# A change to a kernel

A Trainium2 kernel in Tile. Each change is traced through the code before it is run; then its result is given, and at the end why.

## The inputs

From the reference program:

~~~python
D_MODEL = 2048
BATCH = 1
SEQ = 1024
DEPTH = 1
DEC_BATCH = 8
DEC_SEQ = 16
PAST_LEN = 1024
CHUNK = 64
Q_BLOCK = 128
HEAD_DIM = 128
SB_HEADS = 8
RET_HEADS = 8
SB_WIDTH = SB_HEADS * HEAD_DIM
RET_WIDTH = RET_HEADS * HEAD_DIM
MIX_WIDTH = SB_WIDTH + RET_WIDTH
IN_WIDTH = 4 * SB_WIDTH + 4 * RET_WIDTH
ROPE_BASE = 10000.0
EPS = 1e-6
kernel_name = "sandwich_hymba_stickbreak_retention_step"
_drawn_inputs = setup_inputs
def setup_inputs(seed: int = 0) -> dict:
    key = jax.random.key(seed)
    ks = jax.random.split(key, 11)
    f32 = jnp.float32
    nrm = jax.random.normal
    return {
        "x_prompt": nrm(ks[0], (BATCH, SEQ, D_MODEL), f32),
        "x_sample": nrm(ks[1], (DEC_BATCH, DEC_SEQ, D_MODEL), f32),
        "cache_sb_k": nrm(ks[2], (DEPTH, DEC_BATCH, PAST_LEN, SB_HEADS, HEAD_DIM), f32),
        "cache_sb_v": nrm(ks[3], (DEPTH, DEC_BATCH, PAST_LEN, SB_HEADS, HEAD_DIM), f32),
        "state_ret": nrm(ks[4], (DEPTH, DEC_BATCH, RET_HEADS, HEAD_DIM, HEAD_DIM), f32),
        "norm_pre": 1.0 + 0.05 * nrm(ks[5], (DEPTH, D_MODEL), f32),
        "w_in": nrm(ks[6], (DEPTH, D_MODEL, IN_WIDTH), f32) * (D_MODEL ** -0.5),
        "sb_head_norm": 1.0 + 0.05 * nrm(ks[7], (DEPTH, SB_WIDTH), f32),
        "ret_head_norm": 1.0 + 0.05 * nrm(ks[8], (DEPTH, RET_WIDTH), f32),
        "w_out": nrm(ks[9], (DEPTH, MIX_WIDTH, D_MODEL), f32) * (MIX_WIDTH ** -0.5),
        "norm_post": 1.0 + 0.05 * nrm(ks[10], (DEPTH, D_MODEL), f32),
    }
def setup_inputs(seed=0):
    import zlib
    import numpy as np
    out = dict(_drawn_inputs(seed))
    spreads = {}
    factors = {}
    for name, (base, spread) in spreads.items():
        noise = np.random.default_rng([zlib.crc32(name.encode()), seed]).standard_normal(out[name].shape)
        drawn = base * np.exp(spread * noise) if base else spread * noise
        out[name] = __import__('jax').numpy.asarray(drawn.astype(out[name].dtype))
    for name, factor in factors.items():
        out[name] = (out[name] * factor).astype(out[name].dtype)
    return out
~~~

## The kernel

This version passes the check below. Parts that the changes do not touch are left out, as marked.

~~~python
import math
from contextlib import ExitStack, nullcontext
import concourse.bass as bass
import concourse.tile as tile
from concourse import mybir
from concourse._compat import with_exitstack
from concourse.masks import make_identity
F32 = mybir.dt.float32
F32R = mybir.dt.float32r
AF = mybir.ActivationFunctionType
ALU = mybir.AluOpType
PSUM = bass.MemoryType.PSUM
DRAM = bass.MemoryType.DRAM
P = 128
D = 2048
KT = D // P
H = 8
NB = 8
DS = 16
PAST = 1024
PT = 8
NT = PT + 1
SAMPLE = PT
WQ = 4
# ... lines 25 to 27 left out
PRE_CUT = 8
PRE_G = 2
D_REST = 8
# ... lines 31 to 34 left out
L_STEP = (46, 46)
# ... lines 36 to 39 left out
D_DTO = 34
D_DTI = 30
D_DTR = 8
V_BUFS = 6
D_RET = (7, 6)
D_RO = (32, 30)
# ... lines 46 to 58 stand in the diff
@with_exitstack
def tile_hybrid_step(
    ctx: ExitStack,
    tc: tile.TileContext,
    x_prompt,
    x_sample,
# ... lines 65 to 85 left out
):
    nc = tc.nc
    GROUPS = (
        dict(tiles=(0, 1, 2, 3, SAMPLE), pieces=((0, 256), (256, 384))),
        dict(tiles=(4, 5, 6, 7), pieces=((0, 512),)),
    )
# ... lines 92 to 96 left out
    NMAX = GROUPS[0]["n"]
    xs_flat = x_sample.rearrange("b t d -> (b t) d")
    ys_flat = y_sample.rearrange("b t d -> (b t) d")
    def x_rows(t):
        return x_prompt[0, t * P : (t + 1) * P, :] if t < PT else xs_flat
    def y_rows(t):
        return y_prompt[0, t * P : (t + 1) * P, :] if t < PT else ys_flat
    const = ctx.enter_context(tc.tile_pool(name="const", bufs=1))
    scr = ctx.enter_context(tc.tile_pool(name="scr", bufs=1, space=DRAM))
    mp = ctx.enter_context(tc.tile_pool(name="mp", bufs=1))
    wp = ctx.enter_context(tc.tile_pool(name="wp", bufs=4))
    accp = ctx.enter_context(tc.tile_pool(name="accp", bufs=2, space=PSUM))
    ident = const.tile([P, P], F32, name="ident")
    make_identity(nc, ident)
    eps = const.tile([P, 1], F32, name="eps")
    nc.vector.memset(eps, EPS)
    dec = const.tile([P, H, 8], F32, name="dec")
    gains = const.tile([P, 2, H], F32, name="gains")
    NB_TOK = GROUPS[1]["n"]
    s_h = scr.tile([P, KT, NB_TOK], F32, name="s_h")
# ... lines 117 to 127 stand in the diff
    def inv_rms(pool, ssq, n, name):
        shape = list(ssq.shape)
        v = pool.tile(shape, F32, name=f"{name}v")
        r = pool.tile(shape, F32, name=f"{name}r")
        u = pool.tile(shape, F32, name=f"{name}u")
        nc.vector.tensor_scalar(v, ssq, 1.0 / n, EPS, ALU.mult, ALU.add)
        nc.scalar.activation(r, v, AF.Sqrt)
        nc.vector.reciprocal(r, r)
        nc.vector.tensor_tensor(u, r, r, ALU.mult)
        nc.vector.tensor_tensor(u, u, v, ALU.mult)
        nc.vector.tensor_scalar(u, u, -0.5, 1.5, ALU.mult, ALU.add)
        nc.vector.tensor_tensor(r, r, u, ALU.mult)
        return r
# ... lines 141 to 143 left out
    product = [None]
    AFTER = mybir.DependencyInfo(mybir.DependencyClass.NoSync, mybir.DependencyReason.DATA)
    def place(inst):
        if product[0] is not None:
            tc.add_manual_dep(inst.ins, product[0].ins.name, AFTER, reason="placed behind a product")
    class Job:
        def __init__(self, steps, after=0):
            self.steps, self.at, self.done = steps, clock[0] + after, False
            jobs.append(self)
    def tick():
        clock[0] += 1
        for job in jobs:
            if job.at <= clock[0]:
                wait = next(job.steps, None)
                jobs.remove(job)
                if wait is None:
                    job.done = True
                else:
                    job.at = clock[0] + wait
                    jobs.append(job)
                return
    def drain(job):
        while job is not None and not job.done:
            tick()
    def moving_part(pool, n, q):
        return [pool.tile([P, WQ, n], F32R, name=f"m{s}{q}", tag=f"m{s}{q}") for s in "hl"]
    def moving(pool, n):
        return [list(x) for x in zip(*(moving_part(pool, n, q) for q in range(KT // WQ)))]
    def load_block(main, k, at, src):
        q, j = divmod(k, WQ)
        for o, m, ap in src(k):
            place(nc.sync.dma_start(main[1][q][:, j, at + o : at + o + m].bitcast(F32), ap))
    def cut_part(main, q, at, n):
        for j in range(0, WQ, 2):
            hi, lo = (x[q][:, j : j + 2, at : at + n] for x in main)
            place(nc.scalar.activation(hi, lo.bitcast(F32), AF.Copy))
            nc.vector.tensor_tensor(lo, lo.bitcast(F32), hi.bitcast(F32), ALU.subtract)
    FULL = "rq rk rv rg ret q k v sg", "rq rk rg ret q k sg"
    order = {
        0: [(step, h) for h in range(H) for step in FULL[h % 2].split()],
        1: [
# ... lines 185 to 192 stand in the diff
    TOGETHER = {(0, "k", 7): ("sg",), (1, "rq", 0): ("rk", "rg", "k"), (1, "rg", 7): ("sg",)}
    REFILL = {
# ... lines 195 to 201 stand in the diff
    def column_load(name, k0, k, col, width):
        def load():
            wr = wp.tile([P, k, width], F32, name=name, tag="wr")
            rows = slice(k0 * P, (k0 + k) * P)
            last_load[0] = nc.sync.dma_start(
                wr, w_in[0, rows, col : col + width].rearrange("(k p) e -> p k e", p=P)
            )
            return wr
        return load
    def both_load(k, lo):
        def load():
            wr = wp.tile([P, 2, 2 * P], F32, name="wrx", tag="wr")
            both = w_in[0, k * P : (k + 1) * P, :].rearrange("p (c e) -> p c e", c=2)
            last_load[0] = nc.sync.dma_start(wr, both[:, :, lo : lo + 2 * P])
            return wr
        return load
    def panel_load(k, lo, width):
        def load():
            wr = wp.tile([P, width], F32, name="wr3", tag="wr")
            last_load[0] = nc.sync.dma_start(wr, w_out[0, k * P : (k + 1) * P, lo : lo + width])
# ... lines 222 to 227 stand in the diff
        if step in ("v", "rv"):
            return [column_load("wrn", 2 * w, 2, at, 2 * P) for w in range(KT // 2)]
        return [column_load("wr", w * WQ, WQ, at, P) for w in range(KT // WQ)]
    last_load = [None]
    to_load = []
    for gi in range(2):
        skip = []
        for step, h in order[gi][1 - gi :]:
            if step == "ret" or (step, h) in skip:
                continue
            group = (step,) + TOGETHER.get((gi, step, h), ())
            skip += [(other, h) for other in group[1:]]
            loads = [projection_loads(other, h) for other in group]
            if len(group) == 1:
                to_load += loads[0]
# ... lines 243 to 252 stand in the diff
        for w in part:
            wr = first[w]() if first else take_w()
            wh = wp.tile([P, WQ, P], F32R, name="wh", tag="wh")
            wl = wp.tile([P, WQ, P], F32R, name="wl", tag="wl")
            split(wh, wl, wr)
            yield w, wh, wl
    def products(mov, acc, pieces, w, wh, wl):
        hi, lo = mov
        for j in range(WQ):
            for n, (lhs, rhs) in enumerate(((wh, hi), (wh, lo), (wl, hi))):
                for a, (o, m) in zip(acc, pieces):
                    last = nc.tensor.matmul(
# ... lines 265 to 273 left out
    def acc_banks(pieces):
        return [accp.tile([P, 512], F32, name=f"acc{i}", tag=f"acc{i}") for i in range(len(pieces))]
    def project(pieces, mov):
        acc = acc_banks(pieces)
        for w, wh, wl in load_w():
# ... lines 279 to 282 left out
        for half in range(2):
# ... lines 284 to 291 left out
    def replace_operand(n, load):
        main = [[], []]
        def begin(q):
            for x, y in zip(main, moving_part(mp, NMAX, q)):
                x.append(y)
            load(main, q)
        run.update(after=main, load=begin, split=lambda q: cut_part(main, q, 0, n))
    def project_rows(g, mov, dst, off):
        hi, lo = mov
        nt = len(g["tiles"])
        banks = [
            accp.tile([P, 2, 2 * P], F32, name=f"accn{b}", tag=f"acc{b % 2}") for b in range((nt + 1) // 2)
        ]
# ... lines 305 to 325 left out
        for b, bank in enumerate(banks):
# ... lines 327 to 331 left out
        hi, lo = mov
        banks = [accp.tile([P, 512], F32, name=f"accx{t}", tag=f"acc{1 - t // 2}") for t in range(4)]
# ... lines 334 to 347 left out
    with ExitStack() as s1:
        tp = s1.enter_context(tc.tile_pool(name="tp", bufs=1))
        ep = s1.enter_context(tc.tile_pool(name="ep", bufs=1))
        def evac_split(acc, hi, lo, off=0):
# ... lines 352 to 373 left out
        ends = {"d": None}
        pair = {}
# ... lines 376 to 386 left out
        mov = moving(mp, NMAX)
        g0 = GROUPS[0]
        with tc.tile_pool(name="p0", bufs=2) as p0, tc.tile_pool(name="p0s", bufs=1) as p0s, tc.tile_pool(
            name="p0p", bufs=4, space=PSUM
        ) as p0p:
# ... lines 392 to 398 left out
                ssq = p0.tile([P, 1], F32, name="ssq", tag="ssq")
# ... lines 400 to 411 left out
            tiles = g0["tiles"]
# ... lines 413 to 456 left out
            def stage_rest():
                for i, t in enumerate(GROUPS[1]["tiles"]):
                    hs = p0s.tile([P, KT, P], F32, name="hs", tag="hs")
# ... lines 460 to 470 left out
            job = Job(stage_rest(), D_REST)
            first = first_inputs(g0, mov, list(zip(acc, g0["pieces"])))
            drain(job)
        kq = s1.enter_context(tc.tile_pool(name="kq", bufs=1))
        zp = s1.enter_context(tc.tile_pool(name="zp", bufs=1))
        op = s1.enter_context(tc.tile_pool(name="op", bufs=2))
        late = s1.enter_context(ExitStack())
        ip = late.enter_context(tc.tile_pool(name="ip", bufs=1))
# ... lines 479 to 485 stand in the diff
        parf = par.rearrange("p a c j t -> p a (c j t)")
        def turn_out(src, tag, q=nc.gpsimd):
            m = src.shape[1] // 32
            s = scr.tile([m, P, 32], F32, name=tag)
            most = 28 if q is nc.gpsimd else m
            for lo in range(0, m, most):
# ... lines 492 to 497 left out
        def turn_in(s, raw, q=nc.sync):
# ... lines 499 to 537 left out
            def done(self, i):
                sq = op.tile([P, P], F32, name="sq", tag="sq", bufs=1)
                nc.scalar.activation(sq, self.o[:, i, :], AF.Square, accum_out=self.ssq[:, i : i + 1])
            def finish(self, b, h, gates, gate, dst):
                rs = inv_rms(op, self.ssq, P, "o")
                nc.vector.tensor_tensor(
                    self.o, self.o, rs.unsqueeze(2).to_broadcast([P, self.nt, P]), ALU.mult
                )
                flat = self.o.rearrange("p k d -> p (k d)")
                s = turn_out(flat, f"s_o{b}_{h}_{self.nt}")
                yield D_TO[phase[0]]
                turn_in(s, flat)
                yield D_TI[phase[0]]
                while gate not in gates:
                    yield 3
                gT = gates[gate]
                n = self.nt * P
                for k in range(self.nt):
                    c = slice(k * P, (k + 1) * P)
                    blk = op.tile([P, P], F32, name="oT", tag="oT", bufs=1)
                    untangle(blk, flat[:, c])
                    nc.vector.scalar_tensor_tensor(
                        gT[:, c], blk, gains[:, b, h : h + 1], gT[:, c], ALU.mult, ALU.mult
                    )
                nc.gpsimd.dma_start(dst, gT[:, :n])
# ... lines 563 to 635 left out
        def decode(h, qs, rest):
# ... lines 637 to 648 left out
            def load(m):
                s, j, c = chunk(m)
                kc = ip.tile([P, 512], F32, name="kc", tag="kc", bufs=4)
                for i in range(4):
                    (nc.gpsimd if i < 2 else nc.sync).dma_start(
                        kc[32 * i : 32 * i + 32, :].rearrange("p (k d) -> p k d", d=32),
                        cache_k[0, 2 * c + j, s * 512 : (s + 1) * 512, h, 32 * i : 32 * i + 32].rearrange(
                            "(k p) d -> p k d", p=32
                        ),
                    )
                return kc
# ... lines 660 to 719 left out
            for k in range(0, 8, 2):
# ... lines 721 to 725 left out
                done = None
                for kk in (k, k + 1):
                    vc = values[kk]
                    for c in range(4):
# ... lines 730 to 735 left out
                        done = done or mm
            out = Out(1, "os")
            od = out.o[:, 0, :]
            nc.vector.tensor_copy(od, po[:, 2 * P : 3 * P])
            for j in range(2):
                nc.vector.scalar_tensor_tensor(
# ... lines 742 to 748 stand in the diff
            def scores(i, kind):
                bs = slice(i * P, (i + 1) * P)
                ps = psz.tile([P, 512], F32, name="rs", tag="z")
                nc.tensor.matmul(ps[:, :P], rk[:, bs], rq[:, bs], start=True, stop=True)
                sc = op.tile([P, P], F32, name="sc", tag="sc")
                nc.vector.tensor_tensor(sc, ps[:, :P], dT[:, kind, :], ALU.mult)
# ... lines 755 to 765 left out
                elif SAMPLE in g["tiles"]:
# ... lines 767 to 795 left out
            if SAMPLE in g["tiles"]:
# ... lines 797 to 833 left out
        def ret_branch(gi, g, h, ret):
            rq, rk = ret["rq"], ret["rk"]
            nt = len(g["tiles"])
# ... lines 837 to 840 left out
            raw = out.o.rearrange("p k d -> p (k d)")
# ... lines 842 to 844 left out
            untangle(rkn[:, :n], raw)
            rkn = rkn.rearrange("p (k d) -> p k d", d=P)
            if SAMPLE in g["tiles"]:
                nc.vector.tensor_scalar(rkn[:, 5, :], rkn[:, 4, :], dec[:, h, 5:6], None, ALU.mult)
                nc.vector.tensor_scalar(rkn[:, 4, :], rkn[:, 4, :], dec[:, h, 4:5], None, ALU.mult)
            nc.vector.tensor_scalar(rkn[:, :4, :], rkn[:, :4, :], dec[:, h, 1:2], None, ALU.mult)
# ... lines 851 to 857 stand in the diff
            kn = ip.tile([P, n], F32, name="kn", tag="kn") if gi else ep.tile([P, n], F32, name="kn", tag="rkn")
            nc.vector.transpose(kn[:, : 4 * P], kT)
            if ks is not None:
                nc.vector.transpose(kn[:, 4 * P :], ks)
            for i in range(4):
                q, ds = slice(32 * i, 32 * i + 32), slice(32 * i, 32 * i + 32)
# ... lines 864 to 875 left out
            out = yield from stick_breaking(tiles, h, q2, keys, rest)
            vn = rest["vn"]
            nc.scalar.dma_start(
                v_prompt[0, 0, tiles[0] * P : (tiles[0] + 4) * P, h, :].rearrange("(t p) d -> p t d", p=P),
                vn[:, off : off + 4, :],
            )
# ... lines 882 to 888 stand in the diff
            def __init__(self, gi, h, last):
                self.gi, self.h, self.last = gi, h, last
                self.rest, self.ret = {}, {}
                self.sb_job = self.ret_job = self.sg_acc = self.q2 = self.k2 = None
                self.g = GROUPS[gi]
                self.tiles = self.g["tiles"][:4]
# ... lines 895 to 898 left out
            def drain_last(self, kind):
                if self.last:
                    drain(getattr(self.last, kind + "_job"))
                    drain({"sb": self.last.rest, "ret": self.last.ret}[kind]["end"])
            def do_rq(self):
                if (self.gi, "rq", self.h) in TOGETHER:
                    banks = [accp.tile([P, 512], F32, name="acc", tag=f"acc{i}") for i in (0, 0, 1, 1)]
                    done = self.end_rq, self.end_rk, self.end_rg, self.end_k
# ... lines 907 to 909 left out
            def end_rq(self, acc):
                if self.last:
                    drain(self.last.ret_job)
                self.ret["rq"] = rope(acc, "rq", *ropes)
            def do_rk(self):
                if "rk" not in self.ret:
                    self.end_rk(project(self.g["pieces"], mov))
            def end_rk(self, acc):
                self.ret["rk"] = rope(acc, "rk", *ropes)
            def do_rv(self):
                pair["r"] = ep.tile([P, 5, 2, P], F32, name="rv", tag="rv")
# ... lines 921 to 929 stand in the diff
                elif "rg" not in self.ret:
                    self.end_rg(project(self.g["pieces"], mov))
            def end_rg(self, acc):
                self.drain_last("ret")
                self.ret["rg"] = gate(acc, "rg")
# ... lines 935 to 938 left out
            def do_q(self):
                nonlocal ip
                acc = project(self.pieces, mov)
                while self.last and "scored" not in self.last.rest:
                    tick()
                if (self.gi, self.h) == (1, 0):
                    drain(self.last.sb_job)
# ... lines 946 to 951 stand in the diff
                    drain(run["dec"])
                    qs = kq.tile([P, P], F32, name="qs", tag="qs")
                    nc.scalar.activation(qs, acc[1][0][:, 2 * P : 3 * P], AF.Copy)
                    run["dec"] = Job(decode(self.h, qs, self.rest), D_DEC)
                if self.k2:
                    self.start_sb()
            def do_k(self):
                if (self.gi, "k", self.h) in TOGETHER:
# ... lines 960 to 965 left out
                    banks = [acc_banks(self.pieces) for _ in range(2)]
# ... lines 967 to 983 left out
                self.k2 = [kq.tile([P, NB_TOK], F32R, name=f"k{c}", tag=f"k{c}") for c in "hl"]
# ... lines 985 to 992 left out
                    old = [ip.tile([P, NB_TOK], F32R, name=f"kp{c}", tag=f"kold{c}") for c in "hl"]
# ... lines 994 to 1002 left out
            def do_v(self):
                if self.last:
                    drain(self.last.sb_job)
                pair["s"] = ip.tile([P, 5 + 3 * self.gi, 2, P], F32, name="vn", tag="vn")
                project_rows(self.g, mov, pair["s"], 4 * self.gi)
                self.own_v()
            def do_x(self):
                banks = project_both(mov)
                drain(self.last.sb_job)
                pair["s"] = ip.tile([P, 8, 2, P], F32, name="vn", tag="vn")
                pair["r"] = ep.tile([P, 5, 2, P], F32, name="rv", tag="rv")
                for t in (2, 3, 0, 1):
                    two = [banks[t][:, c * 2 * P : (c + 1) * 2 * P].rearrange("p (j d) -> p j d", d=P) for c in range(2)]
                    nc.scalar.activation(pair["s"][:, 4 + t], two[0], AF.Copy)
                    nc.vector.tensor_copy(pair["r"][:, t], two[1])
                self.ret["rv"] = pair["r"][:, :, 0, :]
                self.own_v()
            def own_v(self):
                vn = pair["s"][:, :, self.h % 2, :]
# ... lines 1022 to 1027 stand in the diff
                    acc = project(self.pieces, mov)
                self.drain_last("sb")
                sg = ep.tile([P, NB_TOK], F32, name="sg", tag="sg")
                for a, o, m in self.rows_of(acc):
                    gated(sg[:, o : o + m], a[:, :m])
                if self.sample:
                    drain(ends["d"])
                    gs = kq.tile([P, P], F32, name="gs", tag="gs")
                    gated(gs, acc[1][0][:, 2 * P : 3 * P])
                    self.rest["gs"] = gs
# ... lines 1038 to 1043 stand in the diff
                load_rope(gi)
            phase[0] = gi
            heads = []
            for h in range(H):
                heads.append(Head(gi, h, last))
                last = heads[-1]
# ... lines 1050 to 1101 stand in the diff
        drain(run["dec"])
        drain(ends["d"])
    with ExitStack() as s3:
# ... lines 1105 to 1223 stand in the diff
]
_OUTS = [
    (1, PT * P, D), (NB, DS, D), (1, 1, PT * P, H, P), (1, 1, PT * P, H, P), (1, 1, H, P, P),
    (1, NB, DS, H, P), (1, NB, DS, H, P), (1, NB, H, P, P),
]
def _constants():
    import numpy as np
    half = P // 2
# ... lines 1232 to 1265 left out
def kernel(**inputs):
# ... lines 1267 to 1270 left out
    data = {n: np.ascontiguousarray(inputs[n]) for n in _INS}
    data.update(_constants())
    args = [
        nc.dram_tensor(n, a.shape, mybir.dt.from_np(a.dtype), kind="ExternalInput").ap()
        for n, a in data.items()
    ]
    for i, shape in enumerate(_OUTS):
        args.append(nc.dram_tensor(f"out_{i}", shape, F32, kind="ExternalOutput").ap())
# ... lines 1279 to 1282 left out
~~~

## The check

Each version is built for the chip and then run in the instruction-level simulator with its race detector on. The run must end, and the outputs must be finite and agree with the reference within bounds. A version can fail by a data race, a semaphore race, a deadlock, NaN or inf, wrong values, a read of memory that it has not written, or a refusal by the build. The simulator fills memory that was never written with NaN and refuses most reads of bytes that still belong to an earlier tile. Tile gives a tile its slot at its first write; tiles of one tag take their slots in the order in which the code first writes them, while other ready work may be reordered; a deadlock over slots is found when the kernel is built. The race detector takes semaphore waits and drains, with what follows from them, as order. Queue order serves between TensorE's matmuls and transposes, except in the row-tile case below; on another engine it does not order a compute instruction's write after an earlier compute instruction's read, whatever the distance. It also counts as data races, when nothing orders them, two engines on one PSUM bank and 32-partition quadrant, reads included; two matmuls from different row tiles of one tiling mode into one bank and quadrant; and two Pool instructions in which different Q7 cores both read or both write the same 16 partitions, the cores being counted from each operand's start partition. A wait on an engine's compute instruction covers its earlier compute instructions. Most reads of SBUF or PSUM bytes last written under another tensor's name are refused, padding included.

## Change 1, to the kernel above

~~~diff
--- before.py
+++ after.py
@@ -46,13 +46,9 @@
 D_RI = (30, 30)
 D_TO = (40, 40)
 D_TI = (30, 34)
-D_OUT = 3
 D_KL = 29
 D_LATE = 28
-D_TAKE = 40
 D_FIN = 4
-D_AFTER = 62
-D_MQ = 4
 EPS = 1e-6
 SCALE = 1.0 / math.sqrt(P)
 LOG_GAMMA = [math.log(1.0 - 2.0 ** (-5.0 - h)) for h in range(H)]
@@ -117,11 +113,12 @@
     s_k = [scr.tile([P, NB_TOK], F32, name=f"s_k{h}") for h in range(H)]
     s_v = [scr.tile([P, 4, P], F32, name=f"s_v{h}") for h in range(H)]
     s_S = [scr.tile([P, P], F32, name=f"s_S{h}") for h in range(H)]
-    s_ys = [scr.tile([P, P], F32, name=f"s_ys{h}") for h in range(H)]
-    s_y = [
-        [scr.tile([P, g["n"]], F32, name=f"s_y{i}_{e}") for e in range(2 * H)]
-        for i, g in enumerate(GROUPS)
-    ]
+    s_ys = scr.tile([P, H, P], F32, name="s_ys")
+    s_y = [scr.tile([P, 2 * H, g["n"]], F32, name=f"s_y{i}") for i, g in enumerate(GROUPS)]
+    s_t = [scr.tile([P, H, 4, 512], F32, name=f"s_t{u}") for u in range(2)]
+    s_sum = [{n: scr.tile([P, H // 2, 512], F32, name=f"s_{n}_{q}") for n in ("S1", "S2", "s3", "s4")} for q in range(2)]
+    s_raw = scr.tile([P, 4, 512], F32, name="s_raw")
+    ssq_s = const.tile([P, 4], F32, name="ssq_s")
     def split(hi, lo, src):
         nc.scalar.activation(hi, src, AF.Copy)
         nc.vector.tensor_tensor(lo, src, hi.bitcast(F32), ALU.subtract)
@@ -185,8 +182,8 @@
             (s[:-1], int(s[-1]))
             for s in (
                 "rq0 rk0 rg0 k0 rv0 ret0 q0 v0 sg0 rq1 rk1 ret1 rg1 q1 k1 sg1 rq2 rk2 ret2 rg2 q2 k2 x2 sg2 "
-                "rq3 rk3 ret3 rg3 q3 k3 sg3 rq4 rk4 ret4 rg4 q4 k4 x4 sg4 rq5 rk5 ret5 q5 k5 rg5 sg5 "
-                "rq6 rk6 ret6 q6 k6 x6 sg6 rq7 q7 k7 rg6 rk7 ret7 rg7 sg7"
+                "rq3 rk3 ret3 rg3 q3 k3 sg3 rq4 rk4 ret4 rg4 q4 k4 x4 sg4 o4 rq5 rk5 ret5 q5 k5 rg5 sg5 o5 "
+                "rq6 rk6 ret6 q6 k6 x6 sg6 rq7 q7 k7 rg6 rk7 ret7 o6 o7 rg7 sg7"
             ).split()
         ],
     }
@@ -195,7 +192,7 @@
         0: {5: (("load", 0), ("load", 1)), 6: (("split", 0),), 7: (("split", 1),)},
         1: {2: (("load", 2),), 4: (("load", 3),), 6: (("split", 2),), 7: (("split", 3),)},
         2: {5: (("load", 0),), 6: (("load", 1),), 7: (("split", 0),)},
-        3: {0: (("split", 1),), 1: (("load", 2),), 2: (("load", 3),), 5: (("split", 2),), 7: (("split", 3),)},
+        3: {0: (("split", 1),), 1: (("load", 2),), 2: (("load", 3),)},
     }
     COLUMN = {"q": 0, "k": 1, "v": 2, "sg": 3, "rq": 4, "rk": 5, "rv": 6, "rg": 7}
     col = lambda i, h: i * H * P + h * P
@@ -222,6 +219,8 @@
             return wr
         return load
     def projection_loads(step, h):
+        if step == "o":
+            return [panel_load(k, (h - 4) * 512, 512) for k in range(KT)]
         if step == "x":
             return [both_load(k, col(COLUMN["v"], h)) for k in range(KT)]
         at = col(COLUMN[step], h)
@@ -243,10 +242,19 @@
             else:
                 for half in (slice(0, 2), slice(2, 4)):
                     to_load += [load for one in loads for load in one[half]]
-    for chunk in range(3):
-        for p in range(4):
-            width = 256 if (chunk, p) == (2, 3) else 512
-            to_load += [panel_load(k, p * 512, width) for k in range(KT)]
+    UNITS = tuple(zip((0, 0, 1, 1), (0, 1, 0, 1), ("1265734",) * 3 + ("1265374",)))
+    def mixed_load(name, u, k):
+        if name in "123":
+            rows, c = {"1": (k, 2 * u), "2": (H + k, 2 * u), "3": (H + k, 2 * u + 1)}[name]
+            return panel_load(rows, c * 512, 512)
+        def load():
+            wr = wp.tile([P, 512], F32, name="wrt", tag="wr")
+            last_load[0] = nc.sync.dma_start(wr, s_t[u][:, k, "5674".index(name), :])
+            return wr
+        return load
+    for half, u, names in UNITS:
+        for name in names:
+            to_load += [mixed_load(name, u, half * H // 2 + j) for j in range(H // 2)]
     def take_w():
         return to_load.pop(0)()
     def load_w(first=None, part=range(KT // WQ)):
@@ -479,7 +487,7 @@
         psz = s1.enter_context(tc.tile_pool(name="psz", bufs=2, space=PSUM))
         psa = s1.enter_context(tc.tile_pool(name="psa", bufs=1, space=PSUM))
         psd = s1.enter_context(tc.tile_pool(name="psd", bufs=1, space=PSUM))
-        par = const.tile([P, 2, 4, 2, DS], F32, name="par")
+        par = op.tile([P, 2, 4, 2, DS], F32, name="par", bufs=1)
         nc.vector.memset(par, 0.0)
         for j in range(2):
             nc.vector.memset(par[:, j, :, j, :], 1.0)
@@ -742,7 +750,7 @@
                     od, po[:, j * P : (j + 1) * P], dec[:, h, 6 + j : 7 + j], od, ALU.mult, ALU.add
                 )
             out.done(0)
-            ends["d"] = Job(out.finish(0, h, rest, "gs", s_ys[h]), 2)
+            ends["d"] = Job(out.finish(0, h, rest, "gs", s_ys[:, h, :]), 2)
         def retention(gi, g, h, out, rq, rk, rkn, rv):
             dT = op.tile([P, 2, P], F32, name="dT", tag="dT", bufs=1)
             nc.sync.dma_start(dT, c_dt[:, h])
@@ -851,7 +859,7 @@
             while "rv" not in ret:
                 yield 3
             yield from retention(gi, g, h, out, rq, rk, rkn, ret["rv"])
-            ret["end"] = Job(out.finish(1, h, ret, "rg", s_y[gi][H + h]), 2)
+            ret["end"] = Job(out.finish(1, h, ret, "rg", s_y[gi][:, H + h, :]), 2)
         def sb_branch(gi, tiles, h, q2, keys, kT, rest, ks):
             off = 4 * gi
             n = 4 * P if ks is None else 5 * P
@@ -882,7 +890,7 @@
             if gi == 0:
                 nc.scalar.dma_start(v_sample[0].rearrange("b t h d -> (b t) h d")[:, h, :], vn[:, 4, :])
                 nc.scalar.dma_start(s_v[h], vn[:, :4, :])
-            rest["end"] = Job(out.finish(0, h, rest, "sg", s_y[gi][h][:, : 4 * P]), 2)
+            rest["end"] = Job(out.finish(0, h, rest, "sg", s_y[gi][:, h, : 4 * P]), 2)
         def finished(job, end):
             return lambda: job is None or job.done and end["end"].done
         class Head:
@@ -921,9 +929,9 @@
                 project_rows(self.g, mov, pair["r"], 0)
             def do_rg(self):
                 if (self.gi, "rg", self.h) in TOGETHER:
-                    from_y = lambda k: [(0, 3 * P, s_y[0][k][:, : 3 * P])]
-                    replace_operand(
-                        3 * P, lambda main, q: [load_block(main, k, 0, from_y) for k in range(WQ * q, WQ * q + WQ)]
+                    run.update(
+                        load=lambda q: fill(SLOT[q], moving_part(mp, NMAX, q), 0, nc.sync),
+                        split=lambda q: cut(SLOT[q]),
                     )
                     banks = [acc_banks(self.pieces) for _ in range(2)]
                     project_together(banks, self.pieces, mov, REFILL[2], (self.end_rg, self.keep_sg))
@@ -946,6 +954,8 @@
                     drain(run["dec"])
                     late.close()
                     ip = s1.enter_context(tc.tile_pool(name="ip2", bufs=1))
+                    run["tq"] = s1.enter_context(tc.tile_pool(name="tq", bufs=1))
+                    run["sums"] = Job(column_sums(), 2 * D_LATE)
                 self.q2 = [kq.tile([P, NB_TOK], F32R, name=f"q{c}", tag=f"q{c}") for c in "hl"]
                 evac_split(acc, *self.q2)
                 if self.sample:
@@ -1022,6 +1032,27 @@
                 if self.gi == 1:
                     nc.sync.dma_start(vn[:, :4, :], s_v[self.h])
                 self.rest["vn"] = vn
+            def do_o(self):
+                c = self.h - 4
+                if c == 0:
+                    drain(run["ys"])
+                bank = accp.tile([P, 512], F32, name="acco", tag=f"acc{c % 2}")
+                hi, lo = mov
+                for k in range(KT):
+                    wr = take_w()
+                    wh = wp.tile([P, 512], F32R, name="who", tag="wh")
+                    wl = wp.tile([P, 512], F32R, name="wlo", tag="wl")
+                    split(wh, wl, wr)
+                    q, j = divmod(k, WQ)
+                    for n, (a, b) in enumerate(((hi, wh), (hi, wl), (lo, wh))):
+                        product[0] = nc.tensor.matmul(
+                            bank, a[q][:, j, NB_TOK:], b, start=(k == 0 and n == 0), stop=(k == KT - 1 and n == 2)
+                        )
+                        tick()
+                raw = run["tq"].tile([P, 512], F32, name="raw", tag="raw")
+                nc.scalar.activation(raw, bank, AF.Square, accum_out=ssq_s[:, c : c + 1])
+                nc.vector.tensor_copy(raw, bank)
+                nc.gpsimd.dma_start(s_raw[:, c, :], raw)
             def do_sg(self):
                 acc = self.sg_acc
                 if acc is None:
@@ -1038,6 +1069,87 @@
                 self.rest["sg"] = sg
         run = {"dec": None}
         last = None
+        mix = {}
+        def sample_rows(mov):
+            for q in range(4):
+                src = s_ys[:, WQ * q : WQ * q + WQ, :] if q < 2 else s_y[0][:, WQ * q : WQ * q + WQ, NB_TOK:]
+                place(nc.sync.dma_start(mov[1][q][:, :, NB_TOK:].bitcast(F32), src))
+                yield D_KL
+            for q in range(4):
+                cut_part(mov, q, NB_TOK, P)
+                yield D_KL
+        def column_sums():
+            for u in range(2):
+                for k in range(H):
+                    r = run["tq"].tile([P, 2, 2, 512], F32, name="tr", tag="tr")
+                    t = run["tq"].tile([P, 4, 512], F32, name="ts", tag="ts")
+                    for d in range(2):
+                        rows = slice((d * H + k) * P, (d * H + k + 1) * P)
+                        place(nc.sync.dma_start(
+                            r[:, d], w_out[0, rows, u * 1024 : u * 1024 + 1024].rearrange("p (c e) -> p c e", c=2)
+                        ))
+                    yield D_LATE
+                    place(nc.vector.tensor_tensor(t[:, 0], r[:, 0, 0], r[:, 0, 1], ALU.subtract))
+                    nc.vector.scalar_tensor_tensor(t[:, 1], t[:, 0], -1.0, r[:, 1, 1], ALU.mult, ALU.subtract)
+                    yield D_FIN
+                    place(nc.vector.tensor_tensor(t[:, 2], r[:, 1, 1], r[:, 0, 1], ALU.subtract))
+                    nc.vector.scalar_tensor_tensor(t[:, 3], t[:, 1], -1.0, r[:, 1, 0], ALU.mult, ALU.subtract)
+                    yield D_FIN
+                    place(nc.gpsimd.dma_start(s_t[u][:, k], t))
+                    yield D_LATE
+        def row_sums(q):
+            h0, h1 = slice(q * H // 2, (q + 1) * H // 2), slice(H + q * H // 2, H + (q + 1) * H // 2)
+            a11, a12, a21, a22 = (s_y[g][:, hs, :NB_TOK] for g in range(2) for hs in (h0, h1))
+            s = s_sum[q]
+            for name, first, more in (("S1", a21, a22), ("s3", a11, a21), ("S2", s["S1"], a11), ("s4", s["S2"], a12)):
+                place(nc.gpsimd.dma_start(s[name], first))
+                yield D_TI[1]
+                place(nc.gpsimd.dma_start(s[name], more, accum_op=ALU.add))
+                yield D_TI[1]
+        def fill(name, pair, q, queue):
+            h0, h1 = slice(q * H // 2, (q + 1) * H // 2), slice(H + q * H // 2, H + (q + 1) * H // 2)
+            mix[name] = pair
+            src = {"a11": (0, h0), "a12": (0, h1), "a22": (1, h1)}.get(name)
+            src = s_y[src[0]][:, src[1], :NB_TOK] if src else s_sum[q][name]
+            queue.dma_start(pair[1][:, :, :NB_TOK].bitcast(F32), src)
+        def cut(name):
+            for j in range(0, WQ, 2):
+                hi, lo = (x[:, j : j + 2, :NB_TOK] for x in mix[name])
+                nc.scalar.activation(hi, lo.bitcast(F32), AF.Copy)
+                nc.vector.tensor_tensor(lo, lo.bitcast(F32), hi.bitcast(F32), ALU.subtract)
+        SLOT = ("a11", "a12", "S2", "S1")
+        USES = {"1": "a11", "2": "a12", "6": "S2", "5": "S1", "7": "s3", "3": "s4", "4": "a22"}
+        def mixed_product(name, banks, ticks, refill={}, outer=False, done=None):
+            hi, lo = mix[USES[name]]
+            blocks = []
+            def one(k, p):
+                wh, wl = blocks[k]
+                ts = slice(p * P, (p + 1) * P)
+                for n, (a, b) in enumerate(((hi, wh), (hi, wl), (lo, wh))):
+                    product[0] = nc.tensor.matmul(
+                        banks[p], a[:, k, ts], b,
+                        start=(name in "125" and k == 0 and n == 0), stop=(k == H // 2 - 1 and n == 2),
+                        skip_group_check=True,
+                    )
+                    for _ in range(ticks):
+                        tick()
+                if done and k == H // 2 - 1:
+                    done(p)
+            for k in range(H // 2):
+                wr = take_w()
+                for act, q in refill.get(k, ()):
+                    run[act](q)
+                wh = wp.tile([P, 512], F32R, name="wh3", tag="wh")
+                wl = wp.tile([P, 512], F32R, name="wl3", tag="wl")
+                split(wh, wl, wr)
+                blocks.append((wh, wl))
+                if not outer:
+                    for p in range(4):
+                        one(k, p)
+            if outer:
+                for p in range(4):
+                    for k in range(H // 2):
+                        one(k, p)
         for gi in range(2):
             if gi:
                 mov = run["after"]
@@ -1050,52 +1162,19 @@
             if gi == 0:
                 heads[0].ret.update(zip(("rq", "rk", "rg"), first))
             for step, h in order[gi][4 - 4 * gi :]:
+                if (gi, step, h) == (1, "rq", 3):
+                    drain(ends["d"])
+                    run["ys"] = Job(sample_rows(mov), 2)
+                if (gi, step, h) == (1, "q", 6):
+                    run["rows"] = Job(row_sums(0), 2)
+                if (gi, step, h) == (1, "rg", 7):
+                    drain(run["rows"])
+                    drain(run["sums"])
                 getattr(heads[h], "do_" + step)()
-        main = run["after"]
-        def part(gi, tiles, mov, at):
-            return [(t, gi, mov, at + i * P) for i, t in enumerate(tiles)]
-        def fetch(chunk):
-            _, gi, mov, at = chunk[0]
-            n = len(chunk) * P
-            lo = GROUPS[gi]["tiles"].index(chunk[0][0]) * P
-            def src(k):
-                m = n - P if chunk[-1][0] == SAMPLE and k < H else n
-                got = [(0, m, s_y[gi][k][:, lo : lo + m])]
-                return got + ([(m, P, s_ys[k])] if m < n else [])
-            for k in range(KT + WQ):
-                if k < KT:
-                    load_block(mov, k, at, src)
-                q, j = divmod(k - WQ, WQ)
-                if q >= 0 and j == WQ - 1:
-                    cut_part(mov, q, at, n)
-                yield D_MQ
-        def out_panel(chunk, p, pools, ticks, refill={}, between=None, width=512):
-            pool = pools[p % len(pools)]
-            cols = slice(p * 512, p * 512 + width)
-            acc = [pool.tile([P, 512], F32, name="a3", tag=f"acc{n % 2}") for n in range(len(chunk))]
-            for k in range(KT):
-                wr = take_w()
-                for act, q in refill.get(k, ()):
-                    run[act](q)
-                if between and k % 6 == 5:
-                    with tc.issue_after(last_load[0].ins):
-                        next(between, None)
-                wh = wp.tile([P, width], F32R, name="wh3", tag="wh")
-                wl = wp.tile([P, width], F32R, name="wl3", tag="wl")
-                split(wh, wl, wr)
-                q, j = divmod(k, WQ)
-                for a, (_, _, (hi, lo), at) in zip(acc, chunk):
-                    ts = slice(at, at + P)
-                    nc.tensor.matmul(a[:, :width], hi[q][:, j, ts], wh, start=(k == 0), stop=False)
-                    nc.tensor.matmul(a[:, :width], hi[q][:, j, ts], wl, start=False, stop=False)
-                    product[0] = nc.tensor.matmul(
-                        a[:, :width], lo[q][:, j, ts], wh, start=False, stop=(k == KT - 1)
-                    )
-                    for _ in range(ticks):
-                        tick()
-            return acc
-        chunk1 = part(0, (0, 1, 2), main, 0)
-        panel0 = out_panel(chunk1, 0, (accp,), D_OUT, REFILL[3])
+        def four(pool):
+            return [pool.tile([P, 512], F32, name="a3", tag=f"acc{n % 2}") for n in range(4)]
+        chain = four(accp)
+        mixed_product("1", chain, 1, REFILL[3])
         for kind in ("ret", "sb"):
             drain(getattr(last, kind + "_job"))
             drain({"sb": last.rest, "ret": last.ret}[kind]["end"])
@@ -1105,119 +1184,133 @@
         c3 = s3.enter_context(tc.tile_pool(name="c3", bufs=1))
         rp = s3.enter_context(tc.tile_pool(name="rp", bufs=1))
         accq = s3.enter_context(tc.tile_pool(name="accq", bufs=2, space=PSUM))
+        for name in ("s3", "a22"):
+            pair3 = [c3.tile([P, H // 2, NB_TOK], F32R, name=f"{name}{c}") for c in "hl"]
+            fill(name, pair3, 0, nc.gpsimd)
         gpost = c3.tile([P, D], F32, name="gpost")
         nc.gpsimd.dma_start(gpost, norm_post[0].partition_broadcast(P))
-        LAST = slice(7 * 256, 8 * 256)
-        def keep_last(at):
-            hi, lo = main
-            for q in range(KT // WQ):
-                for j in range(0, WQ, 2):
-                    wr = wp.tile([P, 2, 256], F32, name="wr4", tag="wr")
-                    k = (q * WQ + j) * P
-                    nc.sync.dma_start(wr, w_out[0, k : k + 2 * P, LAST].rearrange("(k p) e -> p k e", p=P))
-                    split(hi[q][:, j : j + 2, at : at + 256], lo[q][:, j : j + 2, at : at + 256], wr)
-                    yield D_KL
-        def out_project(chunk, panel0=None, kept=None):
-            m = len(chunk)
-            parts = 4 if kept is None else 5
-            outs = [rp.tile([P, D], F32, name="out", tag="out", bufs=5) for _ in chunk]
-            ssq = rp.tile([P, m, 5], F32, name="ssq3", tag="ssq3", bufs=2)
-            xrs = []
-            def load_x_rows():
-                for t, _, _, _ in chunk:
-                    xr = rp.tile([P, D], F32, name="xr", tag="xr", bufs=3)
-                    nc.sync.dma_start(xr, x_rows(t))
-                    xrs.append(xr)
-                    yield
-            def squares(n, a, c, hold=lambda inst: inst):
+        outs = [[rp.tile([P, 512], F32, name=f"o{t}_{c}") for c in range(4)] for t in range(PT)]
+        ssq = rp.tile([P, PT, 4], F32, name="ssq3")
+        job = Job(row_sums(1), 2)
+        given = {}
+        xrs = {}
+        def give(t, c, bank):
+            o = outs[t][c]
+            n = given[t, c] = given.get((t, c), 0) + 1
+            end = n == (2 if t >= 4 and c % 2 == 0 else 4)
+            if n == 1:
+                nc.scalar.activation(o, bank, AF.Copy)
+            elif end and t >= 4:
+                nc.vector.scalar_tensor_tensor(o, bank, -1.0, o, ALU.mult, ALU.subtract)
+            else:
+                nc.vector.tensor_tensor(o, bank, o, ALU.add)
+            if end:
                 sq = rp.tile([P, 512], F32, name="sq3", tag="sq3")
-                hold(nc.scalar.activation(sq[:, : a.shape[1]], a, AF.Square, accum_out=ssq[:, n, c : c + 1]))
-            def gain(n, a, cols, hold=lambda inst: inst):
-                hold(nc.vector.tensor_tensor(outs[n][:, cols], a, gpost[:, cols], ALU.mult))
-            def scales(n0, n1):
-                tot = rp.tile([P, n1 - n0], F32, name="tot", tag="tot", bufs=2)
-                nc.vector.tensor_reduce(tot, ssq[:, n0:n1, :parts], mybir.AxisListType.X, ALU.add)
-                return inv_rms(rp, tot, D, f"out{n1 - n0}")
-            def most(n0, n1):
-                v = rp.tile([P, n1 - n0], F32, name="most", tag="most")
-                nc.vector.tensor_reduce(v, ssq[:, n0:n1, : parts - 1], mybir.AxisListType.X, ALU.add)
-                nc.vector.tensor_scalar(v, v, -4.0 / D, -4.0 * EPS, ALU.mult, ALU.add)
-                return v
-            def last_scale(n):
-                v, r, u = (rp.tile([P, 1], F32, name=f"last{c}", tag=f"last{c}", bufs=2) for c in "vru")
-                nc.vector.scalar_tensor_tensor(
-                    v, ssq[:, n, parts - 1 : parts], -4.0 / D, rest[:, n : n + 1], ALU.mult, ALU.add
-                )
-                nc.scalar.activation(r, v, AF.Sqrt, scale=-1.0)
-                nc.vector.reciprocal(r, r)
-                nc.vector.scalar_tensor_tensor(u, r, r, v, ALU.mult, ALU.mult)
-                nc.vector.scalar_tensor_tensor(u, u, 3.0, r, ALU.add, ALU.mult)
-                return u
-            def scale(n, rs, c, hold=lambda inst: inst):
-                o = outs[n][:, c * 512 : (c + 1) * 512]
-                hold(nc.vector.scalar_tensor_tensor(o, o, rs, xrs[n][:, c * 512 : (c + 1) * 512], ALU.mult, ALU.add))
-            def store(n, c, q):
+                nc.scalar.activation(sq, o, AF.Square, accum_out=ssq[:, t, c : c + 1])
+                nc.vector.tensor_tensor(o, o, gpost[:, c * 512 : (c + 1) * 512], ALU.mult)
+        def scale(t, c, rs, q):
+            o = outs[t][c]
+            cs = slice(c * 512, (c + 1) * 512)
+            nc.vector.scalar_tensor_tensor(o, o, rs, xrs[t][:, cs], ALU.mult, ALU.add)
+            q.dma_start(y_rows(t)[:, cs], o)
+        def rest_of(c):
+            v = rp.tile([P, 4], F32, name="most")
+            w = rp.tile([P, 4], F32, name="mostw")
+            nc.vector.tensor_reduce(v, ssq[:, 4:8, 0:2], mybir.AxisListType.X, ALU.add)
+            nc.vector.tensor_tensor(w, v, ssq[:, 4:8, c], ALU.add)
+            nc.vector.tensor_scalar(w, w, -4.0 / D, -4.0 * EPS, ALU.mult, ALU.add)
+            return w
+        def last_scale(t, c):
+            v, r, u = (rp.tile([P, 1], F32, name=f"last{x}", tag=f"last{x}", bufs=2) for x in "vru")
+            nc.vector.scalar_tensor_tensor(
+                v, ssq[:, t, c : c + 1], -4.0 / D, rest[0][:, t - 4 : t - 3], ALU.mult, ALU.add
+            )
+            nc.scalar.activation(r, v, AF.Sqrt, scale=-1.0)
+            nc.vector.reciprocal(r, r)
+            nc.vector.scalar_tensor_tensor(u, r, r, v, ALU.mult, ALU.mult)
+            nc.vector.scalar_tensor_tensor(u, u, 3.0, r, ALU.add, ALU.mult)
+            return u
+        def finish_first():
+            tot = rp.tile([P, 4], F32, name="tot")
+            nc.vector.tensor_reduce(tot, ssq[:, 0:4], mybir.AxisListType.X, ALU.add)
+            rs = inv_rms(rp, tot, D, "out")
+            for t in range(4):
+                for c in range(4):
+                    scale(t, c, rs[:, t : t + 1], nc.gpsimd)
+        def finish_sample():
+            v = rp.tile([P, 1], F32, name="sv")
+            nc.vector.tensor_reduce(v, ssq_s, mybir.AxisListType.X, ALU.add)
+            rs = inv_rms(rp, v, D, "smp")
+            for c in range(4):
                 cs = slice(c * 512, (c + 1) * 512)
-                q.dma_start(y_rows(chunk[n][0])[:, cs], outs[n][:, cs])
-            def take_all(acc, p, width, *hold):
-                for n in range(m):
-                    squares(n, acc[n][:, :width], p, *hold)
-                    gain(n, acc[n][:, :width], slice(p * 512, p * 512 + width), *hold)
-                    yield 2
-            rows = load_x_rows()
-            taking = None
-            for p in range(4):
-                width = 512 if kept is None or p < 3 else 256
-                if p == 0 and panel0:
-                    taking = Job(take_all(panel0, 0, 512, place), D_TAKE)
-                    continue
-                acc = out_panel(chunk, p, (accp, accq), 1, {}, rows if p >= 2 else None, width)
-                drain(taking)
-                for _ in take_all(acc, p, width):
-                    pass
-            if kept is None:
-                def close():
-                    rs = scales(0, m)
-                    yield D_FIN
-                    for n in range(m):
-                        for c in range(4):
-                            scale(n, rs[:, n : n + 1], c, place)
-                            store(n, c, nc.gpsimd)
-                            yield D_FIN
-                ends["o"] = Job(close(), 2 * D_FIN)
-                return
-            drain(ends["o"])
-            drain(job)
-            rest = most(0, m)
-            for n, (_, _, (hi, lo), at) in enumerate(chunk):
-                a = accp.tile([P, 512], F32, name="a4", tag=f"acc{n % 2}")[:, :256]
-                ts = slice(at, at + P)
-                for k in range(KT):
-                    q, j = divmod(k, WQ)
-                    wh, wl = (main[c][q][:, j, kept : kept + 256] for c in range(2))
-                    nc.tensor.matmul(a, hi[q][:, j, ts], wh, start=(k == 0), stop=False)
-                    nc.tensor.matmul(a, hi[q][:, j, ts], wl, start=False, stop=False)
-                    nc.tensor.matmul(a, lo[q][:, j, ts], wh, start=False, stop=(k == KT - 1))
-                squares(n, a, 4)
-                rs = last_scale(n)
-                gain(n, a, LAST)
-                for c in (0, 1, 2, 3):
-                    scale(n, rs, c)
-                    store(n, c, nc.sync)
-        side = moving(c3, P)
-        chunk2 = part(1, (4, 5), main, 3 * P), part(1, (6,), side, 0)
-        chunk3 = part(0, (3, SAMPLE), main, 0), part(1, (7,), main, 2 * P)
-        ready = [Job(fetch(c), D_LATE) for c in chunk2]
-        out_project(chunk1, panel0)
-        for job in ready:
-            drain(job)
-        ready = [Job(fetch(c), D_AFTER) for c in chunk3]
-        out_project(chunk2[0] + chunk2[1])
-        for job in ready:
-            drain(job)
-        keep = 3 * P
-        job = Job(keep_last(keep), D_KL)
-        out_project(chunk3[0] + chunk3[1], kept=keep)
+                raw = rp.tile([P, 512], F32, name="rawc", tag="rawc")
+                xr = rp.tile([P, 512], F32, name="xrc", tag="xrc")
+                nc.gpsimd.dma_start(raw, s_raw[:, c, :])
+                nc.gpsimd.dma_start(xr, xs_flat[:, cs])
+                yield
+                nc.vector.tensor_tensor(raw, raw, gpost[:, cs], ALU.mult)
+                nc.vector.scalar_tensor_tensor(raw, raw, rs, xr, ALU.mult, ALU.add)
+                nc.gpsimd.dma_start(ys_flat[:, cs], raw)
+                yield
+        rest = [None]
+        due = {3: ["s3"], 4: ["a22"]}
+        ROWS_AT = {"1": (0, 0), "6": (2, 2), "5": (4, 3), "3": (6, 1)}
+        step = 0
+        sample = finish_sample()
+        for n, (half, u, names) in enumerate(UNITS):
+            final = n == 3
+            pools = (accp, accq) if n % 2 == 0 else (accq, accp)
+            banks = {}
+            for name in names:
+                if step:
+                    banks[name] = (
+                        four(pools[name in "25"]) if name in "125" else banks["1" if name in "674" else "5"]
+                    )
+                else:
+                    banks[name] = chain
+                for combo in due.pop(step, ()):
+                    cut(combo)
+                x1, x2 = 2 * u, 2 * u + 1
+                to = {"1": (0, x1), "2": (0, x1), "6": (0, x2), "3": (0, x2), "7": (4, x2), "5": (4, x2), "4": (4, x1)}
+                base, c = to[name]
+                def done(p):
+                    give(base + p, c, banks[name][p])
+                    if final and name == "4":
+                        t = 4 + p
+                        u_ = last_scale(t, c)
+                        for cc in range(4):
+                            scale(t, cc, u_, nc.sync)
+                if step:
+                    mixed_product(name, banks[name], 1, outer=final and name == "4", done=done)
+                else:
+                    for p in range(4):
+                        done(p)
+                if final and name == "3":
+                    finish_first()
+                if final and name == "7":
+                    rest[0] = rest_of(x2)
+                if n == 1:
+                    next(sample, None)
+                    next(sample, None)
+                used = USES[name]
+                if name == "2":
+                    fill("s4", mix["a12"], half, nc.gpsimd)
+                    due.setdefault(step + 2, []).append("s4")
+                elif name == "3" and not final:
+                    fill("a12", mix["s4"], half if u == 0 else 1, nc.gpsimd)
+                    due.setdefault(step + 2, []).append("a12")
+                elif (half, u) == (0, 1):
+                    if name == "1":
+                        drain(job)
+                    fill(used, mix[used], 1, nc.gpsimd)
+                    due.setdefault(step + 2, []).append(used)
+                if final and name in ROWS_AT:
+                    t, q = ROWS_AT[name]
+                    for i, s in enumerate("hl"):
+                        xr = mp.tile([P, D], F32, name="xr", tag=f"m{s}{q}")
+                        nc.gpsimd.dma_start(xr, x_rows(t + i))
+                        xrs[t + i] = xr
+                step += 1
 _INS = [
     "x_prompt", "x_sample", "cache_sb_k", "cache_sb_v", "state_ret", "norm_pre", "w_in",
     "sb_head_norm", "ret_head_norm", "w_out", "norm_post",
~~~

### Trace

1. Hunks in order.
- Constants `D_OUT`, `D_TAKE`, `D_AFTER`, `D_MQ` go.
- DRAM scratch: `s_ys` becomes one tile, `s_y` one tile per group; new `s_t`, `s_sum`, `s_raw`; new SBUF `ssq_s` [P,4].
- `order[1]` gains `o4`..`o7`.
- `REFILL[3]` loses splits 2 and 3.
- `projection_loads` gains step "o"; `to_load` ends with `UNITS` loads, tag `wr`.
- `par` moves from `const` to `op`.
- Three `finish` targets index the merged `s_ys`, `s_y`.
- `do_rg` refills tags `mh{q}`/`ml{q}` with `fill`/`cut`.
- `do_q` opens pool `tq`, starts `column_sums`.
- `do_o`: PSUM tags `acc0/1`, writes `ssq_s`, `s_raw`.
- New `sample_rows`, `column_sums`, `row_sums`, `fill`, `cut`, `mixed_product`; new drains in the step loop.
- Tail: `out_project` replaced by four units of seven products on `accp`/`accq`.

2. Algebra. S1=A21+A22, s3=A11+A21, S2=S1+A11, s4=S2+A12. With B11=`r[:,0,0]`, B12=`r[:,0,1]`, B21=`r[:,1,0]`, B22=`r[:,1,1]`: t0=B11-B12, t1=B12-B11-B22, t2=B22-B12, t3=B11-B12+B22-B21. "5674" maps 5,6,7,4 to t0..t3. P1=A11B11, P2=A12B21, P6=S2t1, P7=s3t2, P4=A22t3, P5=S1t0, P3=s4B22. Bank "1" runs P1, +P6, +P7, +P4; bank "5" runs P5, +P3.
- C11=P1+P2, correct.
- C12=(P1+P6)+(P5+P3): A11 terms B11+(B12-B11-B22)+B22=B12; S1 terms cancel; A12B22 remains.
- C22 gets P5+(P1+P6+P7): A11 sum 0, A21 gives -B12, A22 gives -B22. Negated at the end by `(bank*-1)-o`.
- C21 gets P1+P6+P7+P4 = -A21B11-A22B21, also negated.
Give counts over two halves: 4, 4, 4, and 2 for `t >= 4 and c % 2 == 0`, matching `end`. The values are right in exact arithmetic, and the hi/lo split keeps three terms.

3. PSUM flags. `start` only for "125" at k=0, n=0; each bank is a whole [P,512] tile. Products 6, 7, 4, 3 add onto set bits. `give` reads the bank between products. The Trainium skill, PSUM page, allows a synchronised read of a partial sum inside a group. The reads and matmuls name one tile, so Tile orders them. Slots: unit 0 has `chain` in `accp` (2 tags x 2), "2" then "5" in `accq`; "2" is read once and released. Unit 1 swaps: "1" takes `accq` after "3" of unit 0, "2" takes `accp` after "4". Eight banks, `psz/psa/psd` closed with s1. No cycle.

4. Weight order. `do_o` takes 16 panels, matching `range(KT)`, in the position given by `order[1]`. The tail takes 4 per name; step 0 is taken inside s1. `s_t` loads come after `drain(run["sums"])` at rg7. With `outer`, four `wh3`/`wl3` are live together; `wp` has `bufs=4`, so it fits exactly.

5. `do_o` operand. `mov` is [P,WQ,NMAX]; pieces 256+384 give 640, `NB_TOK` is 512, so `NB_TOK:` is 128 columns. `sample_rows` writes lo there, `cut_part` writes hi; `drain(run["ys"])` precedes o4. Sources: `s_ys` heads 0..7 for q<2, `s_y[0][:, 8:16, 512:]` for q>=2, written by the ret `finish`. `drain(ends["d"])` precedes the job. `raw` is written by ScalarE then VectorE, which also orders the two reads of `bank`.

6. Are the `s_y` readers traced after their writers? `row_sums(0)` starts at q6 and reads `s_y[1][:, 0:4]` and `[:, 8:12]`. `drain_last` in sg4 and rg4 has finished head 3's end jobs. `row_sums(1)` starts in s3, after the drains of head 7; heads 4..6 were drained by later heads. `drain(job)` at unit 1, name "1", precedes the first half-1 fills of `s_sum[1]`. The accumulating DMAs are on gpsimd, which the Trainium skill, DMA engines page, requires; copy and accumulate name the same DRAM tile, so a wait lies between them.

7. Refill of the m tags. REFILL[2]: load 0, load 1, split 0. REFILL[3]: k=0 split 1, k=1 load 2, k=2 load 3. Splits 2 and 3 were removed. So `mix["S2"]` and `mix["S1"]` get lo by DMA only. Is `cut` called later? `due` starts as `{3: ["s3"], 4: ["a22"]}`. Step 0 ("1", n=0): no branch applies, since `(half,u)` is (0,0). Step 1 ("2"): `fill("s4")`, due[3] gains "s4". Step 2 ("6"): `due.pop(2, ())` is empty, then `mixed_product("6")` takes `hi, lo = mix["S2"]` and issues `matmul(banks[p], hi[:, 0, ts], ...)`.

8. Test of step 7 against the jobs. `run["split"]` is called only for the acts of a `refill` table, in `mixed_product` from `refill.get(k, ())`. The printed REFILL[2] lacks q=2 and q=3, and the call at step 2 passes `refill={}`. In `mixed_product("1", chain, 1, REFILL[3])` k runs 0..3, so keys 5 and 7 could not have been kept. `cut` has no other caller than `due` and `run["split"]`. The keys ever added to `due`: 3 (s3, s4), 4 (a22), 7 (a12 after "3" at step 5), then step+2 from step 7 on. "S2" first enters at step 9 (due 11), "S1" at step 10 (due 12). So at steps 2, 3, 9 and 10 the hi tiles `mh2` and `mh3` of the new generation have no writer. `fill` writes `pair[1]` only. The matmul at step 2 reads hi columns 0..127 of block 0, never written under this tile; the slot, if given, holds the previous `mh2` data of group 1's operand.

9. Unseen lines: 195 to 201 of REFILL are all in the diff, and `project_together` (284 to 291) is left out; from `do_rg` it receives only REFILL[2], whose acts are listed above. Nothing in REFILL[2] or the new REFILL[3] names split 2 or 3.

10. How it shows. Tile gives a slot at the first write, and this tile's first access is a read; its first write is the `cut` at step 11. What the build does with that, the Trainium skill does not say. The check refuses most reads of bytes that belong to an earlier tile, and can fail a version for a read of unwritten memory.

11. Remaining places. "a12" at step 1 was cut by split 1. "s3" cut at step 3, used at 4; "s4" cut at 3, used at 5; "a22" cut at 4, used at 6. "a12" refilled at 5, cut at 7, used at 8. `xr` on the m tags: [P,2048] fp32 is 8 KiB, under the 10 KiB slot; at final "1" `mh0/ml0` are free, at "6" `mh2/ml2`, at "5" `mh3/ml3`, at "3" `mh1/ml1`; `finish_first` needs `xrs[0..3]`, loaded by then. `rest_of(3)` after "7" has `ssq[:,4:8,3]` complete. `finish_sample` needs 9 advances to exhaust but 8 reach the last store; unit 1 gives 14.

12. Space in s3: `mp` 80 KiB, `wp` 24, `outs` 64, `c3` 32+8 less nothing: s3/a22 pairs 4x8=32, `gpost` 8; `sq3`, `rawc`, `xrc` 6. Sum 214 KiB = 219,136 bytes, plus `const` under 1.5 KiB. The Trainium skill, SBUF page, gives about 208 KiB usable. Check each term: `mp` 8 tags x 4x640x4 = 81,920; `wp` 3 tags x 4 x 2,048 = 24,576; `outs` 32 x 2,048 = 65,536; `c3` 32,768+8,192 = 40,960; 6,144 more. Total 219,136, against about 208 KiB usable and 229,376 active. The old tail held 81,920+24,576+16,384+8,192+40,960+24,576+2,048 = 198,656. The new total exceeds 208 KiB by 6 KiB. `wp` and `mp` are opened on `ctx` and stay live.

13. Ranking. Space is met at build: 219,136 bytes of live pools against about 212,992 with the descriptor scratch reserved, which the gpsimd DMAs need. That refusal precedes the uncut S2/S1 read of step 8, which would fail the run if the build passed. Forecast: refusal for lack of SBUF.

Verdict before the run: the build refuses it (chance of passing: 4 in 100).

### Result

The version read memory that it had not written, or went out of bounds.

~~~text
RuntimeError: Attempt to read data for sbuf tensor mh2_21644 (id: 3238) accessed memory that's potentially conflicting with
  - mh2_13177 (line 166, id: 1707)
~~~

## Trying a fix

Step 8 found this fault, after step 7 had followed `due`: `mh2_21644` is the uncut hi tile of "S2", read by product "6", and `mh2_13177` is its slot's previous holder. A repair must cut "S2" before step 2 and "S1", with the same gap, before step 3.

~~~diff
--- before.py
+++ after.py
@@ -1254,5 +1254,5 @@
                 yield
         rest = [None]
-        due = {3: ["s3"], 4: ["a22"]}
+        due = {1: ["S2"], 2: ["S1"], 3: ["s3"], 4: ["a22"]}
         ROWS_AT = {"1": (0, 0), "6": (2, 2), "5": (4, 3), "3": (6, 1)}
         step = 0
~~~

Loads 2 and 3 are issued during product 0, so `mix["S2"]` and `mix["S1"]` exist when the cuts at steps 1 and 2 write their hi tiles, one step before use. The refills at steps 9 and 10 then overwrite written tiles, with cuts due at 11 and 12. No tile or byte is added, and the build already accepted the space. The remaining risk is a hidden fault in the untested tail or its numerical bounds. Chance of passing: 85 in 100.

The patched version passed the check.

The pass confirms that cutting "S2" and "S1" before products "6" and "5" closes the refused read, and that the new tail then ends within the bounds. It does not test the two keys apart, and the patched version was not run on a chip. The patch cures the fault: it writes the missing hi halves and leaves the remainders in lo. It gives up no part of the change. That product "6" made the refused read is likely, since the message names no instruction.

## Why change 1 failed

The deciding rule comes from the check: most reads of bytes that still belong to an earlier tile are refused, and a new tile owns its slot only from its first write. Before the change the `5: (("split", 2),)` and `7: (("split", 3),)` entries of `REFILL[3]` made that write, because `out_panel` ran k over 16 values.

By the code a chip would be harmed: two of the three matmuls would multiply stale hi data.

The trace in hindsight. Steps 7 and 8 found the real cause; step 13 ranked it second: "Space is met at build: 219,136 bytes of live pools against about 212,992". The sum of step 12 recounts correctly: 81,920 + 24,576 + 65,536 + 40,960 + 6,144 = 219,136. What was assumed is the limit. The approximate 208 KiB of the Trainium skill, "SBUF — State Buffer", was taken as the builder's hard bound, although step 12 itself noted 229,376 active bytes, 10,240 above the total. The old tail, 198,656, was below both figures and could not tell which applied. No printed line gives the builder's bound, so the refusal was only possible.

The missing writer was certain from printed lines and should have ranked first, giving the forecast of a refused read. Step 13's "That refusal precedes the uncut S2/S1 read" is false: the failing version was built and reached that read, and the patched version passes with the same pools.

To carry over. When a change shortens a loop that drives a table of load and split actions, list for each refilled hi/lo pair the step that writes hi and the step that first reads it. Where no printed line gives the builder's bound, as here, an SBUF total between 208 and 224 KiB per partition is only a possible refusal and ranks below a read that certainly has no writer.
